# A multi-branch transformer block with attention, convolution, cross-attention and feed-forward layers

A Trainium2 kernel in Tile, and a series of changes to it. Each change is traced through the code, then its result is given.

The kernel keeps activations feature-major in SBUF and runs feed-forward, mixer, feed-forward, second mixer, cross-attention and MLP stages in sequence. Weights stream through a three-slot ring. Each chunk is split into a high and a low F32R part, and `mm3` multiplies with three matmuls into PSUM. `step` issues matmuls together with evacuation generators, and a generator that yields `LATER` is put on `pending` to continue in a later turn. Small work waits in `background`, and `mixer` keeps further projections in the list `fill`, which `filler()` takes from the front between attention phases. Tile derives the semaphores and slot waits from the reads and writes of each tile.

## The inputs

The reference program's inputs, by name, type and shape:

~~~text
x: float32 [1, 256, 1024]
meta_tokens: float32 [16, 1024]
rel_bias_table: float32 [32, 8]
ffn1_norm: float32 [1, 1024]
ffn1_w_in: float32 [1, 1024, 5632]
ffn1_w_out: float32 [1, 2816, 1024]
mix_norm: float32 [1, 1024]
w_in: float32 [1, 1024, 4360]
forget_bias: float32 [1, 8]
fox_q_norm: float32 [1, 64]
fox_k_norm: float32 [1, 64]
swa_q_norm: float32 [1, 64]
swa_k_norm: float32 [1, 64]
swa_sinks: float32 [1, 8]
w_branch_fox: float32 [1, 512, 1024]
w_branch_swa: float32 [1, 512, 1024]
w_out: float32 [1, 1024, 1024]
ffn2_norm: float32 [1, 1024]
ffn2_w_in: float32 [1, 1024, 5632]
ffn2_w_out: float32 [1, 2816, 1024]
mem_2: float32 [1, 256, 1024]
positions_2: int32 [1, 256]
norm_mix_w_2: float32 [1024]
w_in_2: float32 [1024, 2560]
conv_w_2: float32 [31, 512]
conv_b_2: float32 [512]
conv_ln_w_2: float32 [512]
conv_ln_b_2: float32 [512]
ret_gn_w_2: float32 [512]
w_out_2: float32 [1024, 1024]
norm_xattn_w_2: float32 [1024]
norm_mem_w_2: float32 [1024]
xq_w_2: float32 [1024, 1024]
xkv_w_2: float32 [1024, 2048]
xo_w_2: float32 [1024, 1024]
norm_mlp_w_2: float32 [1024]
mlp_up_w_2: float32 [1024, 4096]
mlp_down_w_2: float32 [4096, 1024]
norm_f_w_2: float32 [1024]
~~~

## The kernel

This version passes the check below. Parts that the changes do not touch are left out, as marked.

~~~python
import math
from contextlib import ExitStack
import numpy as np
import concourse.bass as bass
import concourse.tile as tile
from concourse import mybir
from concourse._compat import with_exitstack
F32 = mybir.dt.float32
F32R = mybir.dt.float32r
I32 = mybir.dt.int32
AF = mybir.ActivationFunctionType
ALU = mybir.AluOpType
AX = mybir.AxisListType
P = 128
D = 1024
KD = D // P
SEQ = 256
NMETA = 16
T1 = SEQ + NMETA
TP = 288
XP = 320
LINE = 64
SHIFT, SHIFT1 = 13, 16
WITH_META = ("f1g", "d1", "ka", "fa", "va")
DFF = 2816
MF = DFF // P
DFF2 = 4096
MF2 = DFF2 // P
H = 8
EPS = 1e-6
BIG = 1e30
CH = 2048
LOOK = 4096
LN_EXP = "natural_log_exp_and_others"
SILU = "silu_and_others"
_RATE = (3, 3, 3, 4, 4.8)
def _plan():
    chunks = []
    def tiles(tag, name, m, ks, col, n=P):
        return [((tag, m, k), name, k, col, n) for k in ks]
    def pairs(tag, name, ms, per=2, base=0):
        ms = list(ms)
        for i in range(0, len(ms), per):
            blocks = []
            for m in ms[i : i + per]:
                blocks += tiles(tag, name, m, range(KD), base + m * P)
            chunks.append(blocks)
# ... lines 48 to 54 left out
    def down(tag, name, kt, per):
        for m in range(KD):
            for k0 in range(0, kt, per):
                chunks.append(tiles(tag, name, m, range(k0, min(k0 + per, kt)), m * P))
# ... lines 59 to 119 left out
_CST = {}
_CST_N = 0
# ... lines 122 to 124 left out
_CST_P = -(-_CST_N // 64) * 64
_OH_N = 384 + 272
def _bucket(d):
    n = np.maximum(d, 0)
    nf = np.maximum(n, 1).astype(np.float32)
    large = 16 + (np.log(nf / np.float32(16)) / np.float32(math.log(8.0)) * np.float32(16)).astype(np.int32)
    return np.where(n < 16, n, np.minimum(large, 31))
# ... lines 132 to 139 left out
    def put(name, a):
        o, w = _CST[name]
        c[: a.shape[0], o : o + w] = a
# ... lines 143 to 176 left out
_PAR = {}
_PAR_N = 0
# ... lines 179 to 206 left out
    def feat(m):
        return np.ascontiguousarray(m.T.reshape(KD, P, -1).transpose(1, 0, 2))
    x, meta = a["x"][0], a["meta_tokens"]
    par = np.zeros((P, _PAR_N), f)
    def put(name, v):
        o, n = _PAR[name]
        par[: v.shape[0], o : o + n] = v
# ... lines 214 to 233 left out
class _Weights:
# ... lines 235 to 246 left out
    def load(self, cuts=None, before=None):
# ... lines 248 to 251 left out
        t = self.pool.tile([P, CH], F32, tag="raw", bufs=3, name=f"raw{c}")
# ... lines 253 to 260 left out
    def _part(self, tag, c):
        t = self.pool.tile([P, CH + LINE], F32R, tag=tag, bufs=3, name=f"{tag}{c}")
        return t[:, self.shift[c] : self.shift[c] + CH]
# ... lines 264 to 273 left out
    def piece(self, to, n=1024):
        if to is None or self.done >= to or self.done >= self.total:
            return False
        while sum(self.start[self.free]) <= self.used:
            self.free += 1
        while len(self.begun) < 2 and self.c < min(len(self.start), self.free + 3):
            self._high(n)
        c, a, b = self.begun.pop(0)
        if self.beside:
            self.beside((b - a) / 1024)
        self.nc.vector.tensor_tensor(self.lo[c][:, a:b], self.raw[c][:, a:b], self.hi[c][:, a:b].bitcast(F32),
                                     op=ALU.subtract)
        self.done = self.start[c][0] + b
        if b == self.start[c][1]:
            self.load()
        return True
    def split(self, to, n=1024):
        while self.piece(to, n):
            pass
# ... lines 293 to 300 left out
    def get(self, key):
        c, off, n = self.where[key]
        self.used = max(self.used, self.start[c][0] + off + n)
        return self.hi[c][:, off : off + n], self.lo[c][:, off : off + n]
LATER = object()
class _Core:
    def __init__(self, nc, W):
        self.nc, self.W = nc, W
        self.pending, self.background = [], []
        self.table = None
    def run(self, work, to, n=1024):
        for g in work:
            if not hasattr(g, "__next__"):
                g = g()
                if not hasattr(g, "__next__"):
                    self.W.piece(to, n)
                    continue
            for said in g:
                if said is LATER:
                    self.pending.append(g)
                    break
                self.W.piece(to, n)
    def drain(self):
        while self.pending:
            work, self.pending = self.pending, []
            self.run(work, None)
    def back(self, n, to=None):
        for _ in range(min(n, len(self.background))):
            self.run([self.background.pop(0)], to)
    def step(self, key, mm, evac=(), hook=None, bg=1, last=False, to=None,
             ahead=True):
        W = self.W
# ... lines 333 to 348 left out
    def use(self, which):
        if self.table != which:
            self.nc.scalar.preload_act_table_set(which)
            self.table = which
@with_exitstack
def _program(ctx, tc, I, out, probe=None):
    nc = tc.nc
    V, S, T = nc.vector, nc.scalar, nc.tensor
    probe = probe or (lambda name, ap: None)
    ctx.enter_context(tc.manual_schedule())
    base = ctx.enter_context(tc.tile_pool(name="base", bufs=1))
    wpool = ctx.enter_context(tc.tile_pool(name="wpool", bufs=3))
    psum = ctx.enter_context(tc.tile_pool(name="psum", bufs=5, space=bass.MemoryType.PSUM))
    psum_o = ctx.enter_context(tc.tile_pool(name="psum_o", bufs=3, space=bass.MemoryType.PSUM))
    scratch = ctx.enter_context(tc.tile_pool(name="scratch", bufs=1, space=bass.MemoryType.DRAM))
    uid = [0]
    def name(s):
        uid[0] += 1
        return f"{s}_{uid[0]}"
    spare, turn = [True], [0]
    def bank():
        turn[0] = (turn[0] + 1) % 8
        if spare[0] and turn[0] >= 5:
            return bank_o()
        return psum.tile([P, 512], F32, tag="ps", bufs=5, name=name("ps"))
    def bank_o():
        return psum_o.tile([P, 512], F32, tag="po", bufs=3, name=name("po"))
    def tmp(pool, tag, n=TP, bufs=2, dt=F32):
        t = pool.tile([P, -(-n // LINE) * LINE if pool is base else n], dt, tag=tag, bufs=bufs, name=name(tag))
        return t[:, :n]
    W = _Weights(nc, wpool, I["ws"])
    core = _Core(nc, W)
    use, step, background = core.use, core.step, core.background
    par = base.tile([P, 256], F32, name="par")[:, :_PAR_N]
    c0 = base.tile([P, 192], F32, name="c0")[:, :_CST0_N]
    cst = base.tile([P, _CST_P], F32, name="cst")[:, :_CST_N]
    hA = base.tile([P, KD, TP], F32, tag="hA", name="hA")
    hB = base.tile([P, KD, SEQ], F32, name="hB")
    XH = base.tile([P, KD, XP], F32R, name="XH")
    XL = base.tile([P, KD, XP], F32R, name="XL")
    BM = base.tile([P, 2368], F32, tag="BM", name="BM")[:, : H * 290].rearrange("p (h n) -> p h n", h=H)
    cosr = base.tile([P, SEQ], F32, name="cosr")
    sinr = base.tile([P, SEQ], F32, name="sinr")
    def load_x(a, b):
        nc.sync.dma_start(hA[:, a:b, : T1 + 1], I["xt"][:, a:b])
# ... lines 394 to 398 left out
    def prm(n, j=0, w=1):
        o, _ = _PAR[n]
        return par[:, o + j : o + j + w]
    def k0(n):
        o, w = _CST0[n]
        return c0[:, o : o + w]
    def kc(n):
        o, w = _CST[n]
        return cst[:, o : o + w]
    def c2(ap):
        return ap.rearrange("p (s c) -> p s c", c=P)
    def backwards(ap):
        return ap[:, :, ::-1]
    def wide(t):
        return t.rearrange("p a b -> p (a b)")
    def mm3(o, w, x, start, stop):
        T.matmul(o, w[0], x[0], start=start, stop=False)
        T.matmul(o, w[0], x[1], start=False, stop=False)
        T.matmul(o, w[1], x[0], start=False, stop=stop)
    def high(h_, src, gain=None):
        if gain is None:
            S.activation(h_, src, AF.Copy)
        else:
            S.activation(h_, src, AF.Copy, scale=gain)
    def low(l_, src, h_, gain=None):
        if gain is None:
            V.tensor_tensor(l_, src, h_.bitcast(F32), op=ALU.subtract)
        else:
            V.scalar_tensor_tensor(l_, src, gain, h_.bitcast(F32), op0=ALU.mult, op1=ALU.subtract)
    def squares(acc, src, m, n):
        if m == 0:
            S.activation(acc, src, AF.Square)
            return lambda: None
        sq = tmp(base, "sq")[:, :n]
        S.activation(sq, src, AF.Square)
        return lambda: V.tensor_tensor(acc, acc, sq, op=ALU.add)
    def finish(hm, m, n, gain, acc, hold=None):
        g = prm(gain, m)
        high(XH[:, m, :n], hm, g)
        if hold is None:
            add = squares(acc[:, :n], hm, m, n)
        yield True
        low(XL[:, m, :n], hm, XH[:, m, :n], g)
        if hold is None:
            add()
        else:
            hold.append(lambda: squares(acc[:, :n], hm, m, n)())
    def rsqrt(dst, src):
        use(LN_EXP)
        S.activation(dst, src, AF.Ln, bias=k0("eps")[: dst.shape[0]])
        S.activation(dst, dst, AF.Exp, scale=-0.5)
    def two_parts(h_, l_, x):
        high(h_, x)
        low(l_, x, h_)
        return h_, l_
    def sum_over(o, w, parts):
        for i, part in enumerate(parts):
            T.matmul(o, w, part, start=i == 0, stop=i == 1)
    def rms(acc, n):
        parts = two_parts(*(tmp(base, "sq", dt=F32R)[:, :n] for i in range(2)), acc)
        ps = bank()
        sum_over(ps[:, :n], wr[:, 0], parts)
        r = tmp(base, "r")
        rsqrt(r[:, :n], ps[:, :n])
        return r
    def xs(k, n=SEQ):
        return XH[:, k, :n], XL[:, k, :n]
    wr = base.tile([P, 2, P], F32R, name="wr")
    def exact(i, w):
        high(wr[:, i], w)
    def next_acc():
        return tmp(base, "acc")
    def products(tag, ms, x, evac, ks=range(KD), late=2, out=None, between=(), **kw):
        ks = list(ks)
        ps = {m: bank() for m in ms}
        out = out or (lambda t: t[:, :SEQ])
        def mm():
            cut = len(ks) - (late if len(ms) > 1 else 0)
            for part in (ks[:cut], ks[cut:]):
                for i, m in enumerate(ms):
                    for k in part:
                        mm3(out(ps[m]), W.get((tag, m, k)), x(k), k == ks[0], k == ks[-1])
                    if part and part[0] == ks[0] and i < len(between):
                        between[i]()
        step((tag, ms[0], ks[0]), mm, [lambda m=m: evac(m, ps[m]) for m in ms], to=(tag, ms[-1], ks[-1]), **kw)
    def ffn(f, d, n, h, gain, acc_in, acc_out, bg, together):
        with tc.tile_pool(name="ffn" + f, bufs=2, reuse_waits="tile") as pool:
            AH = pool.tile([P, MF, -(-n // LINE) * LINE], F32R, bufs=1, name="AH" + f)[:, :, :n]
            AL = pool.tile([P, MF, -(-n // LINE) * LINE], F32R, bufs=1, name="AL" + f)[:, :, :n]
            r = []
            stat_at = 0 if together else 1
            def stats():
                r.append(rms(acc_in[:, :n], n))
            def up(ms):
                gu = {m: (bank(), bank()) for m in ms}
                def mm():
                    cut = KD - 1 if len(ms) > 1 else KD
                    for part in (range(cut), range(cut, KD)):
                        for m in ms:
                            for k in part:
                                for o, t in zip(gu[m], "gu"):
                                    mm3(o[:, :n], W.get((f + t, m, k)), xs(k, n), k == 0, k == KD - 1)
                def evac(m):
                    g, u = gu[m]
                    while not r:
                        yield LATER
                    gr, s, a = tmp(pool, "gr")[:, :n], tmp(pool, "s")[:, :n], tmp(pool, "a")[:, :n]
                    V.tensor_tensor(gr, g[:, :n], r[0][:, :n], op=ALU.mult)
# ... lines 507 to 509 left out
                    V.tensor_tensor(a, u[:, :n], s, op=ALU.mult)
                    high(AH[:, m], a)
                    yield
                    low(AL[:, m], a, AH[:, m])
                step((f + "g", ms[0], 0), mm, [lambda m=m: evac(m) for m in ms], hook=stats if ms[0] == stat_at else None,
                     bg=bg, last=ms[-1] == MF - 1, to=(f + "g", ms[-1], 0))
            def down(m, ps):
                t = tmp(pool, "t")[:, :n]
                V.scalar_tensor_tensor(t, ps[:, :n], 0.5, r[0][:, :n], op0=ALU.mult, op1=ALU.mult)
                V.tensor_tensor(h[:, m, :n], h[:, m, :n], t, op=ALU.add)
                yield from finish(h[:, m, :n], m, n, gain, acc_out)
# ... lines 521 to 528 left out
    def attention_pair(pool, st, t, s_of, mask_of, cut):
        two = (t, t + 4)
        def scores():
# ... lines 532 to 535 left out
            for qt in range(2):
                for h in two:
                    lhs, rhs = s_of(h, qt)
                    n = rhs.shape[-1]
                    T.matmul(ps[h][:, at : at + n], lhs, rhs, start=True, stop=True)
                    st["s", h].append(ps[h][:, at : at + n])
                at += n
        def softmax():
            use(LN_EXP)
            both = []
            for h in two:
                st["p", h] = []
                for qt, s in enumerate(st.pop(("s", h))):
                    p = tmp(pool, "p", 276, bufs=8)[:, : s.shape[-1]]
                    mn, sm = tmp(pool, "mn", 1, bufs=8), tmp(pool, "sm", 1, bufs=8)
# ... lines 551 to 562 left out
        def rows():
            for h in two:
                p0, p1 = st.pop(("p", h))
                ps = bank()
                T.transpose(ps[:, 0:P], p0[:, :P], kc("id"))
                T.transpose(ps[:, P : 2 * P], p1[:, :P], kc("id"))
                T.transpose(ps[:, 2 * P : 3 * P], p1[:, cut : cut + P], kc("id"))
                st["t", h] = ps
        def copy():
            for h in two:
                pt = tmp(pool, "pt", 3 * P, bufs=2)
                S.activation(pt, st.pop(("t", h))[:, : 3 * P], AF.Copy)
                st["pt", h] = pt
        def values():
            pt = [st.pop(("pt", h)) for h in two]
            o = [st["o"][t // 2][64 * e : 64 * e + 64, (t % 2) * SEQ : (t % 2 + 1) * SEQ] for e in range(2)]
            for e, h in enumerate(two):
                T.matmul(o[e], st["v"](h, 0), pt[e][:, :SEQ], start=t % 2 == 0, stop=False)
            for e, h in enumerate(two):
                T.matmul(o[e][:, P:], st["v"](h, 1), pt[e][:, SEQ:], start=False, stop=False)
        return scores, softmax, rows, copy, values
    def attention_end(pool, st, OH, OL):
        ps = bank()
        for qt in range(2):
            T.transpose(ps[:, qt * P : (qt + 1) * P], st["pm"][qt], kc("id"))
        pt = tmp(pool, "pmt", SEQ, bufs=2)
        S.activation(pt, ps[:, :SEQ], AF.Copy)
        yield LATER
        for t in range(4):
            T.matmul(st["o"][t // 2][:, (t % 2) * SEQ : (t % 2 + 1) * SEQ], st["vm"][:, t], pt,
                     start=False, stop=t % 2 == 1)
        for i in range(2):
            high(wide(OH[:, 2 * i : 2 * i + 2]), st["o"][i])
        yield
        for i in range(2):
            low(wide(OL[:, 2 * i : 2 * i + 2]), st["o"][i], wide(OH[:, 2 * i : 2 * i + 2]))
    def mixer(acc_in, acc_out):
        with tc.tile_pool(name="mixer", bufs=1, reuse_waits="tile") as pool:
            kz = pool.tile([P, H, T1], F32, tag="kz", name="kz")
            qz = pool.tile([P, H, SEQ], F32, tag="qz", name="qz")
            OFH = pool.tile([P, 4, SEQ], F32R, name="OFH")
            OFL = pool.tile([P, 4, SEQ], F32R, name="OFL")
            ks = pool.tile([P, 2, T1 + 1], F32, name="ks")
            qs = pool.tile([P, 4, SEQ], F32, name="qs")
            vf = pool.tile([P, 2, 512], F32, name="vf")
            vfm = pool.tile([P, 4, P], F32, name="vfm")
            vs = pool.tile([P, 2, P], F32, name="vs")
            vsm = pool.tile([P, 4, P], F32, name="vsm")
            gates = (hB, pool.tile([P, KD, SEQ], F32, name="gb"))
            pmf = [pool.tile([P, P], F32, tag="pm", bufs=4, name=f"pmf{i}") for i in range(2)]
            pms = [pool.tile([P, P], F32, tag="pm", bufs=4, name=f"pms{i}") for i in range(2)]
            gq = pool.tile([P, 2], F32, name="gq")
            lf = [tmp(pool, "y", 256 + T1)[:H] for i in range(2)]
            cr = tmp(pool, "p", T1, bufs=8)[:H]
            gp = nc.gpsimd
            gp.memset(kz, 0.0)
            gp.memset(qz, 0.0)
            gp.memset(qz[64:65, 0:4], 1.0)
            gp.memset(qz[0:1, 4:8], 1.0)
            gp.memset(ks, 0.0)
            gp.memset(lf[0][:, :256], 0.0)
            gp.memset(lf[1][:, :256], 0.0)
            V.tensor_scalar(gq[:, 0:1], prm("fq"), -0.125, None, op0=ALU.mult)
            V.tensor_scalar(gq[:, 1:2], prm("sq"), -0.125, None, op0=ALU.mult)
            r = []
            def project(tag, ms, evac, n=SEQ, width=P, **kw):
                products(tag, ms, lambda k: xs(k, n), evac, late=1, out=lambda t: t[:width, :n], **kw)
            def squared_parts(x, n):
                sq = tmp(pool, "rc", T1)[:, :n]
                S.activation(sq, x, AF.Square)
                return two_parts(*(tmp(pool, "s" + c, T1, dt=F32R)[:, :n] for c in "hl"), sq)
            def head_norm(parts, n):
                ss = bank()
                sum_over(ss[:, :n], wr[:, 1], parts)
                def root():
                    rc = tmp(pool, "rc", T1)[:, :n]
                    rsqrt(rc, ss[:, :n])
                    return rc
                return root
            def forget(m, ps):
                f, e, g = (tmp(pool, "p", T1, bufs=8)[:H] for _ in range(3))
                V.tensor_tensor(f, ps[:H, :T1], r[0][:H, :T1], op=ALU.mult)
                V.tensor_scalar(f, f, prm("fb")[:H], None, op0=ALU.add)
                V.scalar_tensor_tensor(e, f, -1.0, f, op0=ALU.mult, op1=ALU.min)
                use(LN_EXP)
                S.activation(g, e, AF.Exp)
                S.activation(g, g, AF.Ln, bias=k0("one")[:H])
                yield LATER
                a, b = lf
                V.scalar_tensor_tensor(a[:, 272:], f[:, :SEQ], 0.0, g[:, :SEQ], op0=ALU.min, op1=ALU.subtract)
                V.scalar_tensor_tensor(a[:, 256:272], f[:, SEQ:], 0.0, g[:, SEQ:], op0=ALU.min, op1=ALU.subtract)
                s = 1
                while s < T1:
                    V.tensor_tensor(b[:, 256:], a[:, 256:], a[:, 256 - s : 256 + T1 - s], op=ALU.add)
                    a, b = b, a
                    s *= 2
                    if s in (4, 32):
                        yield LATER
                V.tensor_copy(cr[:, :P], a[:, 272 : 272 + P])
                V.tensor_copy(cr[:, P:144], a[:, 256:272])
                V.tensor_copy(cr[:, 144:], a[:, 272 + P :])
                gp.dma_start(kz[64:65, 0:4], cr[0:4])
                gp.dma_start(kz[0:1, 4:8], cr[4:8])
            def key_like(ps, write):
                x = tmp(pool, "x", bufs=4)[:, :T1]
                V.tensor_tensor(x, ps[:, :T1], r[0][:, :T1], op=ALU.mult)
                yield
                root = head_norm(squared_parts(x, T1), T1)
                yield LATER
                rc = root()
                yield
                for e in range(2):
                    write(e, slice(64 * e, 64 * e + 64), x, rc)
            def factor(dst, ps, turned):
                order = backwards if turned else lambda ap: ap
                V.tensor_tensor(dst, order(c2(ps[:, :SEQ])), order(c2(r[0][:, :SEQ])), op=ALU.mult)
            def query_like(ps, write, turned=False):
                x = tmp(pool, "x", bufs=4)[:, :SEQ]
                factor(c2(x), ps, turned)
                parts = squared_parts(x, SEQ)
                yield LATER
                root = head_norm(parts, SEQ)
                yield LATER
                rc = root()
                yield
                write(x, rc)
            def key(m, ps):
                def write(e, q, x, rc):
                    for a, b, o in ((0, P, 0), (P, SEQ, 144), (SEQ, T1, P)):
                        V.scalar_tensor_tensor(kz[q, m + 4 * e, o : o + b - a], x[q, a:b], prm("fk")[q], rc[q, a:b],
                                               op0=ALU.mult, op1=ALU.mult)
                return key_like(ps, write)
            def query(m, ps):
                def write(x, rc):
                    for e in range(2):
                        q = slice(64 * e, 64 * e + 64)
                        V.scalar_tensor_tensor(qz[q, m + 4 * e], x[q], gq[q, 0:1], rc[q], op0=ALU.mult, op1=ALU.mult)
                return query_like(ps, write)
            def key_s(m, ps):
                def write(e, q, x, rc):
                    for a, b, o in ((0, P, 0), (P, SEQ, 145), (SEQ, T1, P)):
                        V.scalar_tensor_tensor(ks[q, e, o : o + b - a], x[q, a:b], prm("sk")[q], rc[q, a:b],
                                               op0=ALU.mult, op1=ALU.mult)
                return key_like(ps, write)
            def query_s(m, ps):
                def write(x, rc):
                    V.scalar_tensor_tensor(qs[:, m], x, gq[:, 1:2], rc, op0=ALU.mult, op1=ALU.mult)
                return query_like(ps, write, True)
            def value(ps, dst, meta):
                x = tmp(pool, "x", bufs=4)[:, :SEQ]
# ... lines 713 to 717 left out
                vt = bank()
                T.transpose(vt[:, 0:P], x[:, :P], kc("id"))
                T.transpose(vt[:, P : 2 * P], x[:, P:], kc("id"))
                T.transpose(vt[:, 2 * P : 3 * P], rep, kc("id"))
                yield LATER
                S.activation(dst, c2(vt[:, :SEQ]), AF.Copy)
                meta(vt[:, 2 * P : 3 * P])
            vmask = kc("vmask").rearrange("p (t f) -> p t f", f=P)
            def value_f(m, ps):
                return value(ps, vf[:, :, m * P : (m + 1) * P],
                             lambda vm: V.tensor_tensor(vfm[:, m], vm, vmask[:, m], op=ALU.mult))
            def value_s(m, ps):
                return value(ps, vs, lambda vm: V.tensor_tensor(vsm, vm.unsqueeze(1).broadcast_to((P, 4, P)), vmask,
                                                                op=ALU.mult))
            def gate(i):
                def evac(m, ps):
                    factor(c2(gates[i][:, m]), ps, i == 1)
                return evac
# ... lines 736 to 741 left out
            for m in range(4):
                project("va", (m,), value_f, T1)
            fill = [("kb", 0, key_s, T1)] + [("qb", m, query_s, SEQ) for m in range(4)] + [("vb", 0, value_s, T1)]
            fill += [("ga", m, gate(0), SEQ) for m in range(8)] + [("gb", m, gate(1), SEQ) for m in range(8)]
            def filler():
                tag, m, evac, n = fill.pop(0)
                project(tag, (m,), evac, n)
            filler()
            filler()
            spare[0] = False
            fox = {"pm": pmf, "vm": vfm, "o": [bank_o(), bank_o()],
                   "v": lambda h, j: vf[:, j, (h % 4) * P + 64 * (h // 4) : (h % 4) * P + 64 * (h // 4) + 64]}
            swa = {"pm": pms, "vm": vsm, "v": lambda h, j: vs[:, j, 64 * (h // 4) : 64 * (h // 4) + 64]}
            fmask = kc("fmask")
            pairs = []
            for t in range(4):
# ... lines 758 to 760 left out
            def near(h, qt):
                q = slice(64 * (h // 4), 64 * (h // 4) + 64)
                return qs[q, h % 4, qt * P : (qt + 1) * P], ks[q, h // 4, : (T1 + 1 if qt else 145)]
# ... lines 764 to 766 left out
            for i in range(10):
# ... lines 768 to 772 left out
                    core.run([attention_end(pool, fox, OFH, OFL)], None)
                if i == 9:
                    break
                if i < 8:
                    pairs[i][0]()
                filler()
                if i < 8:
                    core.run([pairs[i][1]], None)
                if i:
                    pairs[i - 1][2]()
                    pairs[i - 1][3]()
                filler()
            OS = pool.tile([P, 8, SEQ], F32R, tag="kz", name="OS")
            OSH, OSL = OS[:, :4], OS[:, 4:]
            core.run([attention_end(pool, swa, OSH, OSL)], None)
            while fill:
                filler()
            core.drain()
            spare[0] = True
            YH = base.tile([P, KD, SEQ], F32R, tag="BM", name="YH")
            YL = pool.tile([P, KD, SEQ], F32R, tag="qz", name="YL")
            def branch(m):
                ps = bank()
                def mm():
                    for k in range(4):
                        mm3(ps[:, :SEQ], W.get(("bf", m, k)), (OFH[:, k], OFL[:, k]), k == 0, k == 3)
                    for k in range(4):
                        mm3(ps[:, SEQ:], W.get(("bs", m, k)), (OSH[:, k], OSL[:, k]), k == 0, k == 3)
                def evac():
                    use(SILU)
                    y = tmp(pool, "y", 256 + T1)
                    for i in range(2):
# ... lines 805 to 808 left out
                    V.tensor_tensor(c2(y[:, :SEQ]), c2(y[:, :SEQ]), backwards(c2(y[:, SEQ : 2 * SEQ])), op=ALU.add)
                    high(YH[:, m], y[:, :SEQ])
                    yield
                    low(YL[:, m], y[:, :SEQ], YH[:, m])
                step(("bf", m, 0), mm, [evac], last=m == KD - 1)
            for m in range(KD):
                branch(m)
            def merge(m, ps):
                V.scalar_tensor_tensor(hB[:, m], ps[:, :SEQ], 0.5, hA[:, m, :SEQ], op0=ALU.mult, op1=ALU.add)
                yield from finish(hB[:, m], m, SEQ, "g_f2", acc_out)
            for m in ((0, 1, 2), (3,), (4,), (5,), (6,), (7,)):
                products("wo", m, lambda k: (YH[:, k], YL[:, k]), merge, last=m[-1] == KD - 1)
    def memory(pool, MH, ML, accm):
        raw = pool.tile([P, KD, SEQ], F32, name="memraw")
        def one(k):
            high(MH[:, k], raw[:, k], prm("g_mem", k))
            add = squares(accm, raw[:, k], k, SEQ)
            yield
            low(ML[:, k], raw[:, k], MH[:, k], prm("g_mem", k))
            add()
        background.append(lambda: nc.sync.dma_start(raw, I["mt"]))
        background.extend([lambda: None] * 3)
        background.extend([lambda k=k: one(k) for k in range(KD)])
    def products_t(tag, j, x, evac, **kw):
        ps = [bank(), bank()]
# ... lines 834 to 843 left out
    def mixer2(acc_in, acc_out, MH, ML, accm, kx, vx, rm, held):
        with tc.tile_pool(name="mixer2", bufs=1, reuse_waits="tile") as pool:
            dec = pool.tile([P, H, 384], F32, tag="dec", name="dec")
            krz = pool.tile([P, H, SEQ], F32, tag="krz", name="krz")
            U = pool.tile([P, 4, 30 + SEQ], F32, name="U")
            cv = pool.tile([P, 4, SEQ], F32, name="cv")
            rq = pool.tile([P, 2, SEQ], F32, name="rqT")
            vr = pool.tile([P, 2, 512], F32, tag="vr", name="vr")
            sg = pool.tile([P, 4, SEQ], F32, name="sg")
            cs = pool.tile([P, 2, SEQ], F32, name="cs")
            rmc = pool.tile([P, 2], F32, name="rmc")
# ... lines 855 to 858 left out
            def stats():
                r.append(rms(acc_in[:, :SEQ], SEQ))
                ps, pc = bank(), bank()
                T.matmul(ps[:, :SEQ], k0("ones"), accm, start=True, stop=True)
                for i in range(2):
                    T.matmul(pc[:, 2 * i : 2 * i + 2], accm[:, i * P : (i + 1) * P], k0("ones")[:, :2], start=True, stop=True)
                rsqrt(rm, ps[:, :SEQ])
                rsqrt(rmc, pc[:, 0:4:2])
            taps, due, rate, turns = [], [0.0], [_RATE[0]], [0]
            def convolve(n):
                while n > 0:
                    some = [t for t in taps if t][:2]
                    if not some:
# ... lines 872 to 877 left out
                return n
            def beside(part):
                due[0] = convolve(due[0] + part * rate[0])
            W.beside = beside
            def glu(ms):
                ab = {m: (bank(), bank()) for m in ms}
                def mm():
                    cut = KD - 1 if len(ms) > 1 else KD
                    for part in (range(cut), range(cut, KD)):
                        for m in ms:
                            for k in part:
                                for o, t in zip(ab[m], "ug"):
                                    mm3(o[:, :SEQ], W.get(("c" + t, m, k)), xs(k), k == 0, k == KD - 1)
# ... lines 891 to 919 left out
                def emit(x, y):
                    V.tensor_tensor(rq[:, m], x, y, op=ALU.add)
                    yield
                return rotary(ps, emit)
            def key(m, ps):
                def emit(x, y):
                    V.tensor_tensor(x, x, y, op=ALU.add)
                    yield
                    for i in range(4):
                        q = slice(32 * i, 32 * i + 32)
                        S.activation(krz[q, 4 * m + i], x[q], AF.Copy)
                return rotary(ps, emit)
            def value(ps):
                rt = r[1]
                for i in range(2):
                    S.activation(vr[:, i], ps[i], AF.Copy, scale=rt[:, i : i + 1])
            def gate(m, ps):
                g = tmp(pool, "br", SEQ)
                V.tensor_tensor(g, ps[:, :SEQ], r[0][:, :SEQ], op=ALU.mult)
                use(SILU)
                S.activation(sg[:, m], g, AF.Silu)
            def mem_key(m, ps):
                S.activation(kx[:, m], ps[:, :SEQ], AF.Copy)
            def mem_value(half):
                def evac(ps):
                    for i in range(2):
                        S.activation(vx[:, i, half * 512 : (half + 1) * 512], ps[i], AF.Copy, scale=rmc[:, i : i + 1])
                return evac
            def mx(k):
                return MH[:, k], ML[:, k]
            def row_factor():
                t = pool.tile([P, 2], F32, name="rt")
# ... lines 952 to 968 left out
            fill += [lambda i=i: products_t("xv", i, mx, mem_value(i)) for i in range(2)]
            def filler():
                fill.pop(0)()
            rate[0] = _RATE[3]
            spare[0] = False
            st, yb = {}, [bank_o(), bank_o()]
            def scores(h):
                ps = bank()
                q = rq[:, h // 4]
                T.matmul(ps[:, :SEQ], krz[:, h, :P], q, start=True, stop=True)
                T.matmul(ps[:, SEQ:384], krz[:, h, P:], q[:, P:], start=True, stop=True)
                st[h] = ps
            def decay(h):
                p = tmp(pool, "pd", 384, bufs=4)
                V.tensor_tensor(p, st[h][:, :384], dec[:, h], op=ALU.mult)
                st[h] = p
# ... lines 985 to 1004 left out
            y = pool.tile([P, 4, SEQ], F32, tag="y", name="y")
            sqy = pool.tile([P, 4, SEQ], F32, tag="vr", name="sqy")
            CH_ = pool.tile([P, KD, SEQ], F32R, tag="dec", name="CH")
            CL_ = pool.tile([P, KD, SEQ], F32R, tag="krz", name="CL")
# ... lines 1009 to 1037 left out
                def mm():
                    for m in ms:
                        o = acc2[m // 2][:, (m % 2) * SEQ : (m % 2 + 1) * SEQ]
                        for k in ks:
                            mm3(o, W.get(("w2", m, k)), (CH_[:, k], CL_[:, k]), first and k == ks[0] and m % 2 == 0,
                                not first and k == ks[-1] and m % 2 == 1)
# ... lines 1044 to 1083 left out
    def cross(acc_in, acc_out, kx, vx, rm, held):
        with tc.tile_pool(name="cross", bufs=1, reuse_waits="tile") as pool:
            qx = pool.tile([P, KD, SEQ], F32, name="qx")
            OH = pool.tile([P, KD, SEQ], F32R, name="OXH")
            OL = pool.tile([P, KD, SEQ], F32R, name="OXL")
            r, st = [], {}
            def query(m, ps):
                V.scalar_tensor_tensor(qx[:, m], ps[:, :SEQ], 1.0 / 16.0, r[0][:, :SEQ], op0=ALU.mult, op1=ALU.mult)
# ... lines 1092 to 1124 left out
            def values(h):
# ... lines 1126 to 1132 left out
                st["o", h] = o
            def parts(h):
                o = st.pop(("o", h))
                oh, ol = wide(OH[:, 2 * h : 2 * h + 2]), wide(OL[:, 2 * h : 2 * h + 2])
                high(oh, o)
                yield
                low(ol, o, oh)
            use(LN_EXP)
            def rest():
                for add in held:
                    add()
# ... lines 1144 to 1166 left out
            def last_values():
                values(3)
                core.run([lambda: parts(3)], None)
            def merge(m, ps):
                V.tensor_tensor(hB[:, m], hB[:, m], ps[:, :SEQ], op=ALU.add)
                yield from finish(hB[:, m], m, SEQ, "g_mlp", acc_out)
# ... lines 1173 to 1175 left out
    def mlp(acc_in, acc_out):
        with tc.tile_pool(name="mlp", bufs=2, reuse_waits="tile") as pool:
            AH = pool.tile([P, MF2, SEQ], F32R, bufs=1, name="AHm")
            AL = pool.tile([P, MF2, SEQ], F32R, bufs=1, name="ALm")
            r = []
            def stats():
                q = rms(acc_in[:, :SEQ], SEQ)
                V.tensor_tensor(q[:, :SEQ], q[:, :SEQ], q[:, :SEQ], op=ALU.mult)
                r.append(q)
            def up(m, ps):
# ... lines 1186 to 1190 left out
                yield
                low(AL[:, m], a, AH[:, m])
            use(LN_EXP)
            products("up", (0, 1, 2), xs, up, late=1, hook=stats)
            for m in range(3, MF2):
                products("up", (m,), xs, up, last=m == MF2 - 1)
            def down(m, ps):
                t = tmp(pool, "t", SEQ)
                V.tensor_tensor(t, ps[:, :SEQ], r[0][:, :SEQ], op=ALU.mult)
                V.tensor_tensor(hB[:, m], hB[:, m], t, op=ALU.add)
                sq = acc_out[:, :SEQ] if m == 0 else tmp(base, "sq")[:, :SEQ]
                S.activation(sq, hB[:, m], AF.Square)
                S.activation(hB[:, m], hB[:, m], AF.Copy, scale=prm("g_f", m))
                if 0 < m < KD - 1:
                    V.tensor_tensor(acc_out[:, :SEQ], acc_out[:, :SEQ], sq, op=ALU.add)
                if m == KD - 1:
                    squared.append(sq)
            squared = []
            use(LN_EXP)
            for m in range(KD):
                products("dn", (m,), lambda k: (AH[:, k], AL[:, k]), down, ks=range(MF2), last=m == KD - 1)
            ps = bank()
            T.matmul(ps[:, :SEQ], k0("ones"), acc_out[:, :SEQ], start=True, stop=False)
            T.matmul(ps[:, :SEQ], k0("ones"), squared[0], start=False, stop=True)
            rf = tmp(base, "r")[:, :SEQ]
            rsqrt(rf, ps[:, :SEQ])
            for i in range(0, KD, 2):
                part = hB[:, i : i + 2]
                V.tensor_tensor(part, part, rf.unsqueeze(1).broadcast_to((P, 2, SEQ)), op=ALU.mult)
                (nc.sync if i % 4 else nc.scalar).dma_start(out[:, i : i + 2], part)
    def bias_strips(pool):
        oh = pool.tile([P, _OH_N], F32, name="oh")
        ohm = pool.tile([H, _OH_N], F32, name="ohm")
        row = pool.tile([H, _OH_N], F32, name="row")
        drow = scratch.tile([H, _OH_N], F32, name="drow")
        def loads():
            nc.sync.dma_start(oh, I["oh"])
            nc.sync.dma_start(ohm, I["ohm"])
        def bias():
            ps = [bank(), bank()]
            parts = ((0, 384), (384, _OH_N))
            for t, (a, b) in zip(ps, parts):
                T.matmul(t[:H, : b - a], prm("tab", 0, 8), oh[:, a:b], start=True, stop=True)
            yield LATER
            for t, (a, b) in zip(ps, parts):
                V.tensor_tensor(row[:, a:b], t[:H, : b - a], ohm[:, a:b], op=ALU.add)
        def store():
            nc.sync.dma_start(drow, row)
        def strips():
            d = drow[:, :]
            for dst, at, n in ((0, 0, P), (145, P, P), (128, 384, NMETA), (273, 384 + P, NMETA)):
                src = bass.AP(tensor=d.tensor, offset=d.offset + at, ap=[[1, P], [_OH_N, H], [1, n]])
                nc.sync.dma_start(BM[:, :, dst : dst + n], src)
            for c in (144, 289):
                V.tensor_scalar(BM[:, :, c], prm("sink", 0, 8), -1.0, None, op0=ALU.mult)
        nop = lambda: None
        background.extend([loads, nop, nop, nop, bias, nop, nop, store, nop, strips])
    def angles(pool):
        posi = pool.tile([P, SEQ], I32, name="posi")
# ... lines 1250 to 1254 left out
        rnd = 1.5 * 2.0 ** 23
        add = background.append
        def ts(o, i, s1, s2, o1, o2):
            add(lambda: V.tensor_scalar(o, i, s1, s2, op0=o1, op1=o2))
        def axpy(o, i, c, b):
            add(lambda: V.scalar_tensor_tensor(o, i, c, b, op0=ALU.mult, op1=ALU.add))
# ... lines 1261 to 1263 left out
        add(lambda: V.tensor_copy(t, posi))
        add(lambda: V.tensor_scalar(a, t, k0("invf"), None, op0=ALU.mult))
        ts(k, a, 1.0 / two_pi, rnd, ALU.mult, ALU.add)
        ts(k, k, rnd, None, ALU.subtract, ALU.bypass)
# ... lines 1268 to 1283 left out
        def sines():
            use(SILU)
            S.activation(sinr, a, AF.Sin)
            S.activation(cosr, t, AF.Sin)
        add(sines)
    acc = next_acc()
    for k in range(KD):
        g = hA[:, k, T1 : T1 + 1]
        high(XH[:, k, :T1], hA[:, k, :T1], g)
        low(XL[:, k, :T1], hA[:, k, :T1], XH[:, k, :T1], g)
        W.piece((k + 1) * 256, n=256)
    W.split(CH + 512)
    for k in range(KD):
        squares(acc[:, :T1], hA[:, k, :T1], k, T1)()
        if k % 4 == 3:
            W.piece(2 * CH)
    W.split(2 * CH)
    exact(0, k0("ones"))
    background.append(lambda: None)
    background.append(lambda: None)
    background.append(lambda: nc.sync.dma_start(cst, I["cst"]))
    background.extend([lambda: None] * 4)
    background.append(lambda: exact(1, kc("bd")))
    acc2 = next_acc()
    with tc.tile_pool(name="early", bufs=1, side="right") as early:
        bias_strips(early)
        angles(early)
        ffn("f1", "d1", T1, hA, "g_mix", acc, acc2, bg=3, together=False)
        while background:
            core.back(1)
        core.drain()
    probe("h1", hA[:, :, :T1])
    acc, acc2 = acc2, next_acc()
    mixer(acc, acc2)
    probe("h2", hB)
    acc, acc2 = acc2, next_acc()
    MH = base.tile([P, KD, SEQ], F32R, tag="hA", name="MH")
    ML = base.tile([P, KD, SEQ], F32R, tag="BM", name="ML")
    accm = base.tile([P, SEQ], F32, name="accm")
    rm = base.tile([P, SEQ], F32, name="rm")
    with tc.tile_pool(name="mem", bufs=1, side="right", reuse_waits="tile") as mpool:
        memory(mpool, MH, ML, accm)
        ffn("f2", "d2", SEQ, hB, "g_mix2", acc, acc2, bg=1, together=True)
        while background:
            core.back(1)
    probe("h3", hB)
    acc, acc2 = acc2, next_acc()
    with tc.tile_pool(name="kvm", bufs=1, side="right", reuse_waits="tile") as kv:
        kx = kv.tile([P, KD, SEQ], F32, name="kx")
        vx = kv.tile([P, 2, D], F32, name="vx")
        held = []
        mixer2(acc, acc2, MH, ML, accm, kx, vx, rm, held)
        probe("h4", hB)
        acc, acc2 = acc2, next_acc()
        cross(acc, acc2, kx, vx, rm, held)
        probe("h5", hB)
    acc, acc2 = acc2, next_acc()
    mlp(acc, acc2)
def kernel(**inputs):
    import concourse.bacc as bacc
# ... lines 1344 to 1346 left out
    I = {k: nc.dram_tensor(f"in_{k}_dram", v.shape, mybir.dt.from_np(v.dtype), kind="ExternalInput").ap()
         for k, v in arrays.items()}
    out = nc.dram_tensor("out_0_dram", (P, KD, SEQ), F32, kind="ExternalOutput").ap()
# ... lines 1350 to 1355 left out
~~~

## The check

Each version is built for the chip and then run in the instruction-level simulator with its race detector on. The run must end, and the outputs must be finite and agree with the reference within bounds. A version can fail by a data race (a PSUM bank conflict among them), a semaphore race, a deadlock, NaN or inf, wrong values, a read of memory that it has not written, or a refusal by the build. The simulator fills memory that was never written with NaN and refuses most reads of bytes that still belong to an earlier tile. Tile gives a tile its slot at its first write; tiles of one tag take their slots in the order in which the code first writes them, while other ready work may be reordered; a deadlock over slots is found when the kernel is built.

## Change 1, to the kernel above

~~~diff
--- before.py
+++ after.py
@@ -1298,7 +1298,6 @@
         if k % 4 == 3:
             W.piece(2 * CH)
     W.split(2 * CH)
-    exact(0, k0("ones"))
     background.append(lambda: None)
     background.append(lambda: None)
     background.append(lambda: nc.sync.dma_start(cst, I["cst"]))
~~~

The change removes the call `exact(0, k0("ones"))` that stood after `W.split(2 * CH)`, and leaves the background call `exact(1, kc("bd"))` in place. Two things are to be checked: whether `wr[:, 1]` is written before `head_norm` uses it as an operand, and whether `wr[:, 0]` is written before `sum_over` in `rms` reads it.

`exact(i, w)` is `high(wr[:, i], w)`, one Scalar copy that writes the 128 columns of index `i` alone. The surviving call, `background.append(lambda: exact(1, kc("bd")))`, is appended five places after the load of `cst`. `while background:` empties the list before `mixer(acc, acc2)` is called, and `head_norm` is local to `mixer`. `wr[:, 1]` is therefore written before it becomes an operand.

`rms` calls `sum_over(ps[:, :n], wr[:, 0], parts)`, whose two matmuls take the 128 by 128 block at index 0 as stationary operand. The call `ffn("f1", ...)` gets there first, through its hook `stats`. The deleted line was the call of `exact` with `i` equal to 0, and `exact(1, ...)` covers the other index. Index 0, 512 bytes per partition, has no write ahead of these matmuls.

Tile orders a read behind the writes it has seen and cannot supply a missing one. The first matmul of `rms` reads unwritten SBUF; a chip would form the sums from whatever bytes lay there.

Verdict: it reads memory that it has not written, or goes out of bounds.

Result: the version read memory that it had not written, or went out of bounds.

~~~text
RuntimeError: Attempt to read data for sbuf tensor wr_97 (id: 18) accessed memory that's uninitialized
~~~

## Change 2, to the kernel above

~~~diff
--- before.py
+++ after.py
@@ -447,25 +447,14 @@
         use(LN_EXP)
         S.activation(dst, src, AF.Ln, bias=k0("eps")[: dst.shape[0]])
         S.activation(dst, dst, AF.Exp, scale=-0.5)
-    def two_parts(h_, l_, x):
-        high(h_, x)
-        low(l_, x, h_)
-        return h_, l_
-    def sum_over(o, w, parts):
-        for i, part in enumerate(parts):
-            T.matmul(o, w, part, start=i == 0, stop=i == 1)
     def rms(acc, n):
-        parts = two_parts(*(tmp(base, "sq", dt=F32R)[:, :n] for i in range(2)), acc)
         ps = bank()
-        sum_over(ps[:, :n], wr[:, 0], parts)
+        T.matmul(ps[:, :n], k0("ones"), acc, start=True, stop=True)
         r = tmp(base, "r")
         rsqrt(r[:, :n], ps[:, :n])
         return r
     def xs(k, n=SEQ):
         return XH[:, k, :n], XL[:, k, :n]
-    wr = base.tile([P, 2, P], F32R, name="wr")
-    def exact(i, w):
-        high(wr[:, i], w)
     def next_acc():
         return tmp(base, "acc")
     def products(tag, ms, x, evac, ks=range(KD), late=2, out=None, between=(), **kw):
@@ -627,15 +616,13 @@
             r = []
             def project(tag, ms, evac, n=SEQ, width=P, **kw):
                 products(tag, ms, lambda k: xs(k, n), evac, late=1, out=lambda t: t[:width, :n], **kw)
-            def squared_parts(x, n):
-                sq = tmp(pool, "rc", T1)[:, :n]
+            def head_norm(x, n):
+                sq = tmp(pool, "sqh")[:, :n]
                 S.activation(sq, x, AF.Square)
-                return two_parts(*(tmp(pool, "s" + c, T1, dt=F32R)[:, :n] for c in "hl"), sq)
-            def head_norm(parts, n):
                 ss = bank()
-                sum_over(ss[:, :n], wr[:, 1], parts)
+                T.matmul(ss[:, :n], kc("bd"), sq, start=True, stop=True)
                 def root():
-                    rc = tmp(pool, "rc", T1)[:, :n]
+                    rc = tmp(pool, "rc")[:, :n]
                     rsqrt(rc, ss[:, :n])
                     return rc
                 return root
@@ -667,7 +654,7 @@
                 x = tmp(pool, "x", bufs=4)[:, :T1]
                 V.tensor_tensor(x, ps[:, :T1], r[0][:, :T1], op=ALU.mult)
                 yield
-                root = head_norm(squared_parts(x, T1), T1)
+                root = head_norm(x, T1)
                 yield LATER
                 rc = root()
                 yield
@@ -679,9 +666,7 @@
             def query_like(ps, write, turned=False):
                 x = tmp(pool, "x", bufs=4)[:, :SEQ]
                 factor(c2(x), ps, turned)
-                parts = squared_parts(x, SEQ)
-                yield LATER
-                root = head_norm(parts, SEQ)
+                root = head_norm(x, SEQ)
                 yield LATER
                 rc = root()
                 yield
@@ -785,8 +770,6 @@
             OS = pool.tile([P, 8, SEQ], F32R, tag="kz", name="OS")
             OSH, OSL = OS[:, :4], OS[:, 4:]
             core.run([attention_end(pool, swa, OSH, OSL)], None)
-            while fill:
-                filler()
             core.drain()
             spare[0] = True
             YH = base.tile([P, KD, SEQ], F32R, tag="BM", name="YH")
@@ -1298,12 +1281,9 @@
         if k % 4 == 3:
             W.piece(2 * CH)
     W.split(2 * CH)
-    exact(0, k0("ones"))
     background.append(lambda: None)
     background.append(lambda: None)
     background.append(lambda: nc.sync.dma_start(cst, I["cst"]))
-    background.extend([lambda: None] * 4)
-    background.append(lambda: exact(1, kc("bd")))
     acc2 = next_acc()
     with tc.tile_pool(name="early", bufs=1, side="right") as early:
         bias_strips(early)
~~~

The change replaces the two-part F32R sums in `rms` and `head_norm` with single F32 matmuls, removes `wr` and its helpers, and drops the `while fill` loop after the attention pairs. Two things are to be checked: whether `k0("ones")` and `kc("bd")` are loaded before those matmuls read them, and whether the remaining `filler()` calls empty `fill` before `branch` reads `gates`.

The deleted `exact(0, k0("ones"))` read the `ones` columns of `c0` ahead of `ffn("f1", ...)`, and the first `rms` runs inside that call. A load that served the earlier read also stands before the later one. `kc("bd")` lies in `cst`, whose DMA is a background entry; `while background:` empties that list before `mixer`, which contains `head_norm`. Tile makes the matmuls wait for those writes, so the first place holds.

`fill` holds 1 + 4 + 1 + 8 + 8 = 22 entries. Two `filler()` calls stand before the pair loop. Inside it, `if i == 9:` breaks before the fillers, so trips 0 to 8 make two calls each: 2 + 18 = 20. `fill.pop(0)` takes from the front, which leaves `("gb", 6, ...)` and `("gb", 7, ...)`. `core.drain()` runs generators already pending, not entries of `fill`.

Slices 6 and 7 of `gb`, 2048 bytes per partition, stay unwritten. `for m in range(KD):` still calls `branch(6)` and `branch(7)`, which read bytes left from before the `mixer` pool opened; a chip would gate with stale data.

Verdict: it reads memory that it has not written, or goes out of bounds.

Result: the version read memory that it had not written, or went out of bounds.

~~~text
RuntimeError: Attempt to read data for sbuf tensor gb_2416 (id: 245) accessed memory that's potentially conflicting with
  - ALf1_182 (line 476, id: 40)
~~~

## Change 3, to the kernel above

~~~diff
--- before.py
+++ after.py
@@ -785,8 +785,6 @@
             OS = pool.tile([P, 8, SEQ], F32R, tag="kz", name="OS")
             OSH, OSL = OS[:, :4], OS[:, 4:]
             core.run([attention_end(pool, swa, OSH, OSL)], None)
-            while fill:
-                filler()
             core.drain()
             spare[0] = True
             YH = base.tile([P, KD, SEQ], F32R, tag="BM", name="YH")
~~~

The change removes the `while fill: filler()` loop that stood between the final `attention_end` and `core.drain()` in `mixer`. Two things are to be checked: whether the remaining `filler()` calls empty `fill`, so that every slice of `gates` is written before `branch` reads it, and whether the weight chunks `W` streams are still consumed in an order that reaches the `bf` and `bs` blocks.

`fill` starts with one `kb`, four `qb`, one `vb`, eight `ga` and eight `gb` entries, 22 in all. Two `filler()` calls precede the pair loop, and trips 0 to 8 make two each; trip 9 leaves at `if i == 9:` first. That is 20 calls, and `fill.pop(0)` takes the oldest, so `("gb", 6, ...)` and `("gb", 7, ...)` stay in the list. `core.drain()` only resumes `pending`. `gate(1)` writes `gates[1][:, m]` through `factor`, so slices 6 and 7 of the tile `gb`, 2 x 256 x 4 = 2048 bytes per partition, get no write.

`get` finds a key through `self.where` and sets `self.used` with `max`, so skipped keys move no offset. Two skipped projections are 2 x 8 x 128 = 2048 columns, one `CH`, and `piece` may begin chunks with an index below `self.free + 3`. The stream still reaches `bf` and `bs`.

`branch` is therefore called for all eight `m`. At 6 it reads a slice of `gb` that still carries what lay there before the `mixer` pool opened. A chip would gate with that stale data.

Verdict: it reads memory that it has not written, or goes out of bounds.

Result: the version read memory that it had not written, or went out of bounds.

~~~text
RuntimeError: Attempt to read data for sbuf tensor gb_2424 (id: 248) accessed memory that's potentially conflicting with
  - ALf1_184 (line 487, id: 41)
~~~
